# A change to a kernel

A Trainium2 kernel in raw Bass. Each change is traced through the code before it is run; then its result is given, and at the end why.

## The inputs

From the reference program:

~~~python
D_MODEL = 1024
BATCH = 1
SEQ = 512
DEPTH = 2
CHUNK = 64
Q_BLOCK = 128
N_MIXERS = 2
N_CONV_LAYERS = (DEPTH + 1) // 2
N_ATTN_LAYERS = DEPTH // 2
CONV_WIDTH = 31
N_HEADS = 8
HEAD_DIM = D_MODEL // N_HEADS // 2
V_DIM = 2 * HEAD_DIM
N_GROUPS = 4
EXPERTS_PER_GROUP = 8
N_EXPERTS = N_GROUPS * EXPERTS_PER_GROUP
TOP_K = 2
D_EXPERT = D_MODEL // 2
ROW_BLOCK = 256
EPS = 1e-6
kernel_name = "hybrid_conv_diffattn_hmoe"
_drawn_inputs = setup_inputs
def setup_inputs(seed: int = 0) -> dict:
    key = jax.random.key(seed)
    ks = iter(jax.random.split(key, 32))
    f32 = jnp.float32
    def nrm(shape, scale):
        return jax.random.normal(next(ks), shape, f32) * scale
    def gain(shape):
        return 1.0 + nrm(shape, 0.02)
    D, NC, NA = D_MODEL, N_CONV_LAYERS, N_ATTN_LAYERS
    return {
        "x": nrm((BATCH, SEQ, D), 1.0),
        "norm1_g": gain((DEPTH, D)),
        "norm2_g": gain((DEPTH, D)),
        "conv_w_in": nrm((NC, D, 2 * D), D ** -0.5),
        "conv_b_in": nrm((NC, 2 * D), 0.02),
        "conv_dw": nrm((NC, CONV_WIDTH, D), CONV_WIDTH ** -0.5),
        "conv_dw_b": nrm((NC, D), 0.02),
        "conv_ln_g": gain((NC, D)),
        "conv_ln_b": nrm((NC, D), 0.02),
        "conv_w_out": nrm((NC, D, D), D ** -0.5),
        "conv_b_out": nrm((NC, D), 0.02),
        "attn_w_qkv": nrm((NA, D, 3 * D), D ** -0.5),
        "attn_q_g": gain((NA, HEAD_DIM)),
        "attn_k_g": gain((NA, HEAD_DIM)),
        "attn_lq1": nrm((NA, HEAD_DIM), 0.1),
        "attn_lk1": nrm((NA, HEAD_DIM), 0.1),
        "attn_lq2": nrm((NA, HEAD_DIM), 0.1),
        "attn_lk2": nrm((NA, HEAD_DIM), 0.1),
        "attn_subln_g": gain((NA, V_DIM)),
        "attn_w_o": nrm((NA, D, D), D ** -0.5),
        "moe_w_grp": nrm((DEPTH, D, N_GROUPS), D ** -0.5),
        "moe_b_grp": nrm((DEPTH, N_GROUPS), 0.01),
        "moe_w_exp": nrm((DEPTH, D, N_EXPERTS), D ** -0.5),
        "moe_b_exp": nrm((DEPTH, N_EXPERTS), 0.01),
        "moe_w1": nrm((DEPTH, N_EXPERTS, D, D_EXPERT), D ** -0.5),
        "moe_w3": nrm((DEPTH, N_EXPERTS, D, D_EXPERT), D ** -0.5),
        "moe_w2": nrm((DEPTH, N_EXPERTS, D_EXPERT, D), D_EXPERT ** -0.5),
    }
def setup_inputs(seed=0):
    import zlib
    import numpy as np
    out = dict(_drawn_inputs(seed))
    spreads = {}
    factors = {'attn_q_g': 4.045,
     'attn_k_g': 3.078,
     'attn_lq1': 5.234,
     'attn_subln_g': 2.832,
     'moe_b_grp': 8.0,
     'moe_b_exp': 3.95}
    for name, (base, spread) in spreads.items():
        noise = np.random.default_rng([zlib.crc32(name.encode()), seed]).standard_normal(out[name].shape)
        drawn = base * np.exp(spread * noise) if base else spread * noise
        out[name] = __import__('jax').numpy.asarray(drawn.astype(out[name].dtype))
    for name, factor in factors.items():
        out[name] = (out[name] * factor).astype(out[name].dtype)
    return out
~~~

## The kernel

This version passes the check below. Parts that the changes do not touch are left out, as marked.

~~~python
import math
from contextlib import ExitStack
import concourse.bass as bass
from concourse import mybir
F32 = mybir.dt.float32
F16 = mybir.dt.float16
BF16 = mybir.dt.bfloat16
I32 = mybir.dt.int32
ALU = mybir.AluOpType
ACT = mybir.ActivationFunctionType
AX = mybir.AxisListType
P = 128
D = 1024
T = 512
NT = T // P
NC = D // P
EPS = 1e-6
TAPS = 31
TAP_BUFS = 3
# ... lines 20 to 23 left out
GROUPS = 4
PER_GROUP = 8
EXPERTS = GROUPS * PER_GROUP
D_EXPERT = 512
ROUTES = GROUPS + EXPERTS
# ... lines 29 to 37 left out
LAYERS = 2
MIX_UNITS = (6, 8)
MOE_UNITS = 3 * EXPERTS
FIRST = (0, MIX_UNITS[0] + MOE_UNITS)
ROUTE_LOADS = 16 * (12 + 6 * LAYERS)
LAMBDA_INIT = 0.8 - 0.6 * math.exp(-0.3 * 1)
def trunk(nc, x, norm1_g, norm2_g, conv_w_in, conv_b_in, conv_dw, conv_dw_b, conv_ln_g, conv_ln_b,
# ... lines 45 to 52 left out
    with ctx:
        x_res = sb("x_res", [P, NT, D])
        hT = sb("hT", [P, NC, T])
# ... lines 56 to 60 left out
        ident = sb("ident", [P, P])
        ones = sb("ones", [P, P])
# ... lines 63 to 70 left out
        eps = sb("eps", [P, 1])
# ... lines 72 to 75 left out
        norm_g = sb("norm_g", [P, 2 * LAYERS, NC])
        w_route = sb("w_route", [P, LAYERS, NC, ROUTES])
        b_route = sb("b_route", [1, LAYERS, ROUTES])
        chan = sb("chan", [P, NC, TAPS + 5])
# ... lines 80 to 84 left out
        gain_sb = sb("gain_sb", [P, LAYERS, NC])
# ... lines 86 to 90 left out
        banks2 = [ctx.enter_context(nc.psum_tensor(f"banks{2 * i}_{2 * i + 1}", [P, 2, 512], F32)) for i in range(4)]
        bank = [banks2[i // 2][:, i % 2, :] for i in range(8)]
        xn_dram = [nc.dram_tensor(f"xn_dram{l}", [2 * T, D // 2], F32, kind="Internal").ap() for l in range(LAYERS)]
        y_dram = [nc.dram_tensor(f"y_dram{l}", [2 * ASSIGN, D // 2], F32, kind="Internal").ap() for l in range(LAYERS)]
        def small_at(a, n=1):
            return small[:, a:a + n]
        ssq, std, rstd = small_at(0, NT), small_at(4, NT), small_at(8, NT)
        consts_ready, params_loaded, x_loaded = sem("consts_ready"), sem("params_loaded"), [sem(f"x_loaded{t}") for t in range(NT)]
        gain_loaded, route_loaded = sem("gain_loaded"), sem("route_loaded")
# ... lines 100 to 103 left out
        ssq_done, std_done, xn_done = sem("ssq_done"), sem("std_done"), sem("xn_done")
        xt_ready, xt_taken = sem("xt_ready"), sem("xt_taken")
        x_done = sem("x_done")
# ... lines 107 to 111 left out
        xn_stored, logits_ready, exp_in, exp_done = sem("xn_stored"), sem("logits_ready"), sem("exp_in"), sem("exp_done")
# ... lines 113 to 123 left out
        main = [{n: sem(f"{n}_main{l}") for n in names} for l in range(LAYERS)]
        over = [{n: sem(f"{n}_over{l}") for n in names} for l in range(LAYERS)]
        xe_loaded = [[sem(f"xe_loaded{l}_{s}") for s in range(2)] for l in range(LAYERS)]
        y_stored = [[sem(f"y_stored{l}_{s}") for s in range(2)] for l in range(LAYERS)]
        over_xe = [sem(f"over_xe{l}") for l in range(LAYERS)]
        over_y = [sem(f"over_y{l}") for l in range(LAYERS)]
        over_w = [sem(f"over_w{l}") for l in range(LAYERS)]
        over_w2 = [sem(f"over_w2{l}") for l in range(LAYERS)]
        at_copied = [sem(f"at_copied{l}") for l in range(LAYERS)]
        at_copied_over = [sem(f"at_copied_over{l}") for l in range(LAYERS)]
# ... lines 134 to 150 left out
        def w_chunks(n):
            return unit(n).rearrange("p (c n) -> p c n", c=NC)
        xn = area1[:].rearrange("p (t f) -> p t f", t=NT)
        sq_ct = area1[:].rearrange("p (c t) -> p c t", c=NC)
        uT = area2[:].rearrange("p (c t) -> p c t", c=NC)
        chan_rows = area3[0:TAPS + 5, 0:D]
        b_out = area3[0:1, 3072:3072 + D]
# ... lines 158 to 174 left out
        lg = r2(0, NT * ROUTES).rearrange("p (t r) -> p t r", t=NT)
# ... lines 176 to 211 left out
        junk = scratch[:, 4608:5632]
        pairs = [(h, b) for h in range(HEADS) for b in range(NT)]
        score = banks2[0]
        qk_bank = [bank[2], bank[3]]
        ss_bank = bank[4][:, 0:4 * NT]
        rs_bank = [bank[4], bank[1]]
        v_bank, aT_bank, o_bank = bank[5], bank[6], bank[7]
# ... lines 219 to 233 left out
        N_PRE = (0, 2)
        N_MOE = (1, 3)
        @block.sync
        def _(sp):
            def load_unit(dst, halves, done):
                for h in range(2):
                    sp.dma_start(dst[h], halves[h]).then_inc(done, 16)
# ... lines 241 to 244 left out
            def mix_unit(n, src):
                load_unit(chunk_halves(unit(n)), src, unit_loaded[n % RING])
            def moe_weights(l, freed, meanwhile):
                n0 = FIRST[l] + MIX_UNITS[l]
# ... lines 249 to 253 left out
                def load_expert_unit(i, s):
                    src = expert_units(i * 2 + s // 3)[s % 3]
                    load_unit(flat_halves(unit(n0 + s)), src, unit_loaded[(n0 + s) % RING])
# ... lines 257 to 266 left out
                def over_tile(j):
                    e = sp.value_load(ctl[0:1, bass.ds(j + 1, 1)], min_val=0, max_val=EXPERTS - 1)
                    for k, w in enumerate(expert_units(e)):
                        load_unit(flat_halves(unit(n0 + MOE_UNITS + k)), w, over_w[l] if k < 2 else over_w2[l])
# ... lines 271 to 280 left out
            for t in range(NT):
                sp.dma_start(x_res[:, t, :], x[0, t * P:(t + 1) * P, :]).then_inc(x_loaded[t], 16)
                if t == 0:
                    sp.dma_start(norm_g[:, 0, :], norm1_g[0].rearrange("(h p j) -> p h j", h=2, j=4)).then_inc(gain_loaded, 16)
            mix_unit(0, cols_dram(w_in, 0))
            mix_unit(1, cols_dram(w_in, D))
# ... lines 287 to 290 left out
            sp.dma_start(b_out, conv_b_out).then_inc(params_loaded, 16)
            mix_unit(2, cols_dram(w_in, 512))
            mix_unit(3, cols_dram(w_in, D + 512))
            for n in range(2):
                mix_unit(4 + n, rows_dram(w_out, n * 512))
            for n, g in ((1, norm2_g[0]), (2, norm1_g[1]), (3, norm2_g[1])):
                sp.dma_start(norm_g[:, n, :], g.rearrange("(h p j) -> p h j", h=2, j=4)).then_inc(route_loaded, 16)
            for s, (lo, vec) in enumerate(((0, attn_q_g), (64, attn_q_g), (0, attn_k_g), (64, attn_k_g))):
                sp.dma_start(qk_g[lo:lo + 64, s // 2:s // 2 + 1], vec[0].rearrange("(p o) -> p o", o=1)).then_inc(route_loaded, 16)
            sp.dma_start(sub_g[:], attn_subln_g[0].rearrange("(p o) -> p o", o=1)).then_inc(route_loaded, 16)
            for s, vec in enumerate((attn_lq1, attn_lk1, attn_lq2, attn_lk2)):
                sp.dma_start(lam_in[:, s, :], vec.to_broadcast([P, HEAD_DIM])).then_inc(route_loaded, 16)
            for l in range(LAYERS):
                for h in range(2):
                    rows = lambda w: w[l].rearrange("(h p j) n -> p h j n", h=2, j=4)[:, h]
                    sp.dma_start(w_route[:, l, 4 * h:4 * h + 4, 0:GROUPS], rows(moe_w_grp)).then_inc(route_loaded, 16)
                    sp.dma_start(w_route[:, l, 4 * h:4 * h + 4, GROUPS:ROUTES], rows(moe_w_exp)).then_inc(route_loaded, 16)
                sp.dma_start(b_route[:, l, 0:GROUPS], moe_b_grp[l:l + 1, :]).then_inc(route_loaded, 16)
                sp.dma_start(b_route[:, l, GROUPS:ROUTES], moe_b_exp[l:l + 1, :]).then_inc(route_loaded, 16)
            n0 = FIRST[1]
            w_qkv, w_o = attn_w_qkv[0], attn_w_o[0]
            qkv_cols = (0, D, 2 * D, 512, D + 512, 2 * D + 512)
            done = main[0]
            def last_qkv():
                for n in range(3, 6):
                    sp.wait_ge(done["up_ready" if n < 5 else "y_ready"], EXPERTS)
                    mix_unit(n0 + n, cols_dram(w_qkv, qkv_cols[n]))
# ... lines 318 to 321 left out
            for n in range(3):
                mix_unit(n0 + n, cols_dram(w_qkv, qkv_cols[n]))
            sp.wait_ge(qk_ready, 8)
            for n in range(2):
                mix_unit(n0 + 6 + n, rows_dram(w_o, n * 512))
            moe_weights(1, [(v_ready, 4), (qk_ready, 15), (qk_ready, 16), (v_ready, 8)] + [(mix_ready, 16)] * 2,
                        lambda: None)
            for t in range(NT):
                sp.wait_ge(x_done, 12 + t + 1)
                sp.dma_start(out[0, t * P:(t + 1) * P, :], x_res[:, t, :]).then_inc(out_stored, 16)
            sp.wait_ge(out_stored, 16 * NT)
        @block.gpsimd
        def _(pool):
            g = nc.gpsimd
            linked = [0]
            def link(ins):
                linked[0] += 1
                ins.then_inc(pool_chain, 1)
                pool.wait_ge(pool_chain, linked[0])
            link(g.memset(ones[:], 1.0))
            link(g.memset(eps[:], EPS))
# ... lines 343 to 358 left out
            link(g.memset(ident[:], 0.0))
            link(g.affine_select(out=ident[:], in_=ident[:], compare_op=ALU.not_equal, fill=1.0, base=0,
# ... lines 361 to 366 left out
            for ct in range(NC):
                for w in range(1, POOL_TAPS):
# ... lines 369 to 372 left out
                    g.tensor_tensor(pacc[ct % 2], pacc[ct % 2], tap[(k - 1) % TAP_BUFS], ALU.add).then_inc(tap_added, 1)
# ... lines 374 to 422 left out
                g.memset(step_count[:, 0:1], 0.0).then_inc(moe_over, 1)
            moe_rows(0)
            moe_rows(1)
        @block.scalar
        def _(act):
            a = nc.scalar
            linked = [0]
            def link(ins):
                linked[0] += 1
# ... lines 432 to 446 stand in the diff
            act.wait_ge(chan_taken, 1)
            def gate(ct):
                act.wait_ge(glu_ready, ct + 1)
                a.activation(sg[ct % 2], bank[2 * (ct % 2) + 1][:], ACT.Sigmoid,
                             bias=chan[:, ct, TAPS + 4:TAPS + 5]).then_inc(gate_done, 1)
            gate(0)
            for ct in range(NC):
                act.wait_ge(u_done, ct + 1)
                if ct >= 2:
                    act.wait_ge(conv_done, ct - 1)
                for w in range(POOL_TAPS):
                    k = ct * (POOL_TAPS - 1) + w - 1
                    dst = pacc[ct % 2] if w == 0 else tap[k % TAP_BUFS]
                    if w >= 1 and k >= TAP_BUFS:
                        act.wait_ge(tap_added, k - TAP_BUFS + 1)
                    a.activation(dst, u_buf[ct % 2][:, w:w + T], ACT.Copy, scale=chan[:, ct, w:w + 1]).then_inc(tap_made, 1)
                    if w == POOL_TAPS // 2 and ct + 1 < NC:
                        gate(ct + 1)
                if ct >= 1:
                    squares(ct - 1)
            squares(NC - 1)
            act.wait_ge(ln_var, 1)
            a.activation(ln_r, ln_t, ACT.Sqrt, bias=eps[:]).then_inc(ln_std, 1)
            for ct in range(NC):
                act.wait_ge(ln_x, ct + 1)
                a.activation(uT[:, ct, :], uT[:, ct, :], ACT.Silu, bias=chan[:, ct, TAPS + 2:TAPS + 3],
# ... lines 473 to 480 stand in the diff
                act.wait_ge(exp_in, 2 * l + 1)
                a.activation(g_exp, g_dif, ACT.Exp).then_inc(exp_done, 1)
                act.wait_ge(exp_in, 2 * l + 2)
                a.activation(v4(4), v4(3), ACT.Exp).then_inc(exp_done, 1)
            def silu_of(sems, s, e1):
                act.wait_ge(sems["up_ready"], e1)
                a.activation(s_sb[s][SLOTS:P, :], bank[2 + s][0:SLOTS, :], ACT.Silu).then_inc(sems["silu_done"], 1)
            def take_y(sems, s, e1):
                act.wait_ge(sems["y_ready"], e1)
                a.activation(y_sb[s], bank[6 + s][:], ACT.Copy).then_inc(sems["y_taken"], 1)
# ... lines 491 to 503 left out
                    with act.Fori(0, n_over) as j:
                        silu_of(over[l], 0, j + 1)
                        take_y(over[l], 0, j + 1)
                for s in range(2):
                    act.wait_ge(y_stored[l][s], 16 * (EXPERTS // 2))
                act.wait_ge(moe_over, l + 1)
                for t in range(NT):
                    act.dma_start(y_in[t], y_dram[l][4 * t * P:4 * (t + 1) * P, :].rearrange("(p r) f -> p (r f)", r=4)
                                  ).then_inc(y_loaded[t], 16)
# ... lines 513 to 519 stand in the diff
                act.wait_ge(qk_ready, 2 * h + c + 1)
                a.activation(qk_sqb[c], qk_bank[c][:], ACT.Square).then_inc(qk_sq, 1)
                if h >= 1:
                    act.wait_ge(qk_done, 2 * h - 1 + c)
                a.activation(qk_g_sb[c], qk_bank[c][:], ACT.Copy, scale=qk_g[:, c:c + 1]).then_inc(qk_scaled, 1)
            def take_v(h):
                act.wait_ge(v_ready, h + 1)
                if h >= 2:
                    act.wait_ge(o_ready, 4 * (h - 1))
                a.activation(vh[h % 2].rearrange("p b f -> p (b f)"), v_bank[:], ACT.Copy).then_inc(v_done, 1)
            def probabilities(i):
# ... lines 531 to 535 left out
                for c in range(2):
                    a.activation(p_sb[i % 3][:, c, 0:W], score[:, c, 0:W], ACT.Exp, bias=mx[:, i, c:c + 1],
                                 accum_out=ps[:, i, c:c + 1]).then_inc(p_done, 1)
            def o_squares(h):
                for b in range(NT):
# ... lines 541 to 544 left out
                    a.activation(o_junk, oh[h % 2][:, b, :], ACT.Square, accum_out=o_ssq[:, i:i + 1]).then_inc(o_sq, 1)
# ... lines 546 to 551 left out
            for h, g, e in attention_steps():
# ... lines 553 to 572 left out
                if e is not None:
                    act.wait_ge(o_sq, NT * (e + 1))
                    cols = slice(NT * e, NT * (e + 1))
                    a.activation(o_std[:, cols], o_ssq[:, cols], ACT.Sqrt, bias=eps[:], scale=1.0 / P).then_inc(on_std, 1)
                if h is not None:
                    act.wait_ge(qk_ss, 2 * (h + 1))
                    a.activation(qk_std, ss_bank, ACT.Sqrt, bias=eps[:], scale=1.0 / HEAD_DIM).then_inc(qk_root, 1)
            route(1)
            act.wait_ge(lists_done, 2)
            experts(1)
        @block.vector
        def _(dve):
            v = nc.vector
            linked = [0]
            def link(ins):
# ... lines 588 to 612 stand in the diff
            v.memset(small_at(20), 0.0).then_inc(chan_taken, 1)
            def gated(ct):
                ub = u_buf[ct % 2]
                dve.wait_ge(gate_done, ct + 1)
                if ct >= 2:
                    dve.wait_ge(tap_made, (ct - 1) * POOL_TAPS)
                v.scalar_tensor_tensor(ub[:, PAD:PAD + T], bank[2 * (ct % 2)][:], chan[:, ct, TAPS + 3:TAPS + 4], sg[ct % 2],
                                       ALU.add, ALU.mult).then_inc(u_done, 1)
            gated(0)
            for ct in range(NC):
                ub = u_buf[ct % 2]
                dve.wait_ge(u_done, ct + 1)
                sums = (uT[:, ct, :], acc2)
                k0 = tap_count[0]
                for k, w in enumerate(range(POOL_TAPS, TAPS)):
# ... lines 628 to 630 left out
                    if k < 2:
                        ins = v.tensor_scalar(acc, ub[:, w:w + T], chan[:, ct, w:w + 1],
                                              chan[:, ct, TAPS:TAPS + 1] if k == 0 else 0.0, ALU.mult, ALU.add)
                    else:
                        ins = v.scalar_tensor_tensor(acc, ub[:, w:w + T], chan[:, ct, w:w + 1], acc, ALU.mult, ALU.add)
                    ins.then_inc(dve_taps, 1)
                tap_count[0] += TAPS - POOL_TAPS
                if ct + 1 < NC:
                    gated(ct + 1)
                dve.wait_ge(dve_taps, tap_count[0])
                link(v.tensor_tensor(uT[:, ct, :], uT[:, ct, :], acc2, ALU.add))
                dve.wait_ge(tap_added, (ct + 1) * (POOL_TAPS - 1))
                v.tensor_tensor(uT[:, ct, :], uT[:, ct, :], pacc[ct % 2], ALU.add).then_inc(conv_done, 1)
            dve.wait_ge(stats_ready, 1)
            link(v.tensor_scalar(ln_mu, bank[4][:], 1.0 / D, None, ALU.mult))
            link(v.tensor_tensor(ln_t, ln_mu, ln_mu, ALU.mult))
            link(v.scalar_tensor_tensor(ln_t, bank[5][:], 1.0 / D, ln_t, ALU.mult, ALU.subtract))
            v.tensor_scalar(ln_t, ln_t, 0.0, None, ALU.max).then_inc(ln_var, 1)
            dve.wait_ge(ln_std, 1)
            link(v.reciprocal(ln_r, ln_r))
            for ct in range(NC):
                link(v.tensor_tensor(uT[:, ct, :], uT[:, ct, :], ln_mu, ALU.subtract))
                v.tensor_tensor(uT[:, ct, :], uT[:, ct, :], ln_r, ALU.mult).then_inc(ln_x, 1)
            def add_mix(l):
                for t in range(NT):
                    for n in range(2):
# ... lines 657 to 670 stand in the diff
                grp = lg[:, :, 0:GROUPS]
                iota_g = iota_exp[:, 0:GROUPS].unsqueeze(1).to_broadcast([P, NT, GROUPS])
                iota_e = iota_exp[:].unsqueeze(1).to_broadcast([P, NT, EXPERTS])
                link(v.tensor_reduce(v4(0), grp, AX.X, ALU.max))
                link(v.tensor_tensor(g_dif, grp, bt(v4(0), GROUPS), ALU.subtract))
                v.tensor_scalar(g_eq, g_dif, 0.0, None, ALU.is_ge).then_inc(exp_in, 1)
                dve.wait_ge(exp_in, 2 * l + 1)
                link(v.tensor_scalar(g_cand, g_eq, -99.0, 99.0, ALU.mult, ALU.add))
                link(v.tensor_tensor(g_cand, g_cand, iota_g, ALU.add))
                link(v.tensor_reduce(v4(1), g_cand, AX.X, ALU.min))
                link(v.tensor_tensor(g_eq, iota_g, bt(v4(1), GROUPS), ALU.is_equal))
                link(v.tensor_scalar(g_eq, g_eq, BIG, -BIG, ALU.mult, ALU.add))
                for t in range(NT):
                    link(v.tensor_tensor(sel[:, t, :].rearrange("p (g e) -> p g e", g=GROUPS),
                                         lg[:, t, GROUPS:ROUTES].rearrange("p (g e) -> p g e", g=GROUPS),
                                         bt(g_eq[:, t, :], PER_GROUP), ALU.add))
                for k in range(2):
# ... lines 688 to 690 left out
                    link(v.tensor_scalar(tmp, tmp, -99.0, 99.0, ALU.mult, ALU.add))
                    link(v.tensor_tensor(tmp, tmp, iota_e, ALU.add))
                    link(v.tensor_reduce(v8(0)[:, k * NT:(k + 1) * NT], tmp, AX.X, ALU.min))
                    link(v.tensor_tensor(pick[k], iota_e, bt(v8(0)[:, k * NT:(k + 1) * NT], EXPERTS), ALU.is_equal))
                    if k == 0:
                        link(v.tensor_scalar(tmp, pick[0], -BIG, None, ALU.mult))
                        link(v.tensor_tensor(sel, sel, tmp, ALU.add))
                v.tensor_tensor(both, pick[0], pick[1], ALU.add).then_inc(picks_done, 1)
                v.tensor_tensor(v4(3), v4(5), v4(2), ALU.subtract).then_inc(exp_in, 1)
                dve.wait_ge(exp_done, 2 * l + 1)
                link(v.tensor_reduce(v4(6), g_exp, AX.X, ALU.add))
                dve.wait_ge(exp_done, 2 * l + 2)
                link(v.tensor_scalar(v4(7), v4(4), 1.0, None, ALU.add))
                link(v.tensor_tensor(v4(6), v4(6), v4(7), ALU.mult))
                link(v.reciprocal(gates[:, 0, :], v4(6)))
                link(v.tensor_tensor(gates[:, 1, :], gates[:, 0, :], v4(4), ALU.mult))
                dve.wait_ge(ranks_ready, l + 1)
                link(v.tensor_copy(rank, bank[4][:, 0:P].rearrange("p (t e) -> p t e", t=NT)))
                link(v.tensor_copy(count, bank[4][:, P:P + EXPERTS]))
                cmp_e = cmp.rearrange("p (e s) -> p e s", s=STEPS)
                link(v.tensor_tensor(cmp_e, bt(count, STEPS), steps[:].unsqueeze(1).to_broadcast([P, EXPERTS, STEPS]), ALU.is_gt))
                link(v.tensor_reduce(tiles_e, cmp_e, AX.X, ALU.add))
                link(v.tensor_tensor_scan(tiles_inc, ones[:, 0:EXPERTS], tiles_e, 0.0, ALU.mult, ALU.add))
                link(v.tensor_tensor(tiles_base, tiles_inc, tiles_e, ALU.subtract))
                oc = over_cmp[0:1, :].rearrange("p (j e) -> p j e", e=EXPERTS)
                link(v.tensor_tensor(oc, tiles_inc[0:1, :].unsqueeze(1).to_broadcast([1, OVER, EXPERTS]),
                                     iota_tile[0:1, 0:OVER].unsqueeze(2).to_broadcast([1, OVER, EXPERTS]), ALU.is_le))
                link(v.tensor_reduce(over_e[0:1, 1:OVER + 1], oc, AX.X, ALU.add))
                link(v.tensor_copy(over_e[0:1, 0:1], tiles_inc[0:1, EXPERTS - 1:EXPERTS]))
                link(v.tensor_scalar(ctl[:], over_e[0:1, :], float(EXPERTS), None, ALU.min))
                for k in range(2):
                    link(v.tensor_tensor(tmp, rank, pick[k], ALU.mult))
                    link(v.tensor_reduce(v8(1)[:, k * NT:(k + 1) * NT], tmp, AX.X, ALU.add))
                    link(v.tensor_tensor(tmp, pick[k], tiles_base.unsqueeze(1).to_broadcast([P, NT, EXPERTS]), ALU.mult))
                    link(v.tensor_reduce(v8(2)[:, k * NT:(k + 1) * NT], tmp, AX.X, ALU.add))
                cmp_a = cmp[:, 0:2 * NT * STEPS].rearrange("p (a s) -> p a s", s=STEPS)
                link(v.tensor_tensor(cmp_a, bt(v8(1), STEPS), steps[:].unsqueeze(1).to_broadcast([P, 2 * NT, STEPS]), ALU.is_ge))
                link(v.tensor_reduce(v8(3), cmp_a, AX.X, ALU.add))
                link(v.scalar_tensor_tensor(v8(4), v8(3), -float(SLOTS), v8(1), ALU.mult, ALU.add))
                link(v.tensor_scalar(v8(0), v8(0), 99.0, None, ALU.add))
                link(v.scalar_tensor_tensor(v8(5), v8(3), float(EXPERTS - 1), v8(2), ALU.add, ALU.add))
                link(v.tensor_tensor(v8(5), v8(5), v8(0), ALU.subtract))
                link(v.scalar_tensor_tensor(v8(5), v8(3), 0.0, v8(5), ALU.is_gt, ALU.mult))
                link(v.tensor_tensor(v8(5), v8(5), v8(0), ALU.add))
                link(v.tensor_tensor(hot_slot, iota_slot[:].unsqueeze(1).to_broadcast([P, 2 * NT, P]), bt(v8(4), P), ALU.is_equal))
                link(v.tensor_tensor(hot_tile, iota_tile[:].unsqueeze(1).to_broadcast([P, 2 * NT, TILES]), bt(v8(5), TILES), ALU.is_equal))
                v.tensor_tensor(hot_tile, hot_tile, bt(assign1[:].rearrange("p k t -> p (k t)"), TILES), ALU.mult).then_inc(hot_done, 1)
                dve.wait_ge(lists_ready, l + 1)
                link(v.tensor_scalar(list_pad, bank[4][:, 256:256 + TILES], 0.0, FAR, ALU.is_equal, ALU.mult))
                link(v.tensor_scalar(list_f, bank[4][:, 256:256 + TILES], 2.0, half_m2[:], ALU.mult, ALU.add))
                link(v.tensor_tensor(rows_out[:], list_f, list_pad, ALU.add))
# ... lines 742 to 744 left out
            def take_xT(l, sems, s, e1):
                n = N_MOE[l]
                dve.wait_ge(sems["xT_ready"], e1)
                v.tensor_tensor(xeT[s].rearrange("p j h k -> p (j h) k"),
                                bank[s][:].rearrange("p (c k) -> p c k", k=SLOTS),
                                gain_jh[n], ALU.mult).then_inc(sems["xT_taken"], 1)
            def hidden(sems, s, e1):
                dve.wait_ge(sems["silu_done"], e1)
                v.tensor_tensor(h_sb[s], s_sb[s][SLOTS:P, :], bank[2 + s][SLOTS:P, :], ALU.mult).then_inc(sems["h_done"], 1)
                dve.wait_ge(sems["hid_ready"], e1)
                v.tensor_copy(hidT[s].rearrange("p j k -> p (j k)"), bank[4 + s][:, 0:256]).then_inc(sems["hid_taken"], 1)
            gain_jh = {}
            for l in range(LAYERS):
                n = N_MOE[l]
                g8 = gain_sb[:, l, :]
                gain_jh[n] = g8.unsqueeze(2).to_broadcast([P, NC, SLOTS])
            def experts(l):
# ... lines 762 to 765 left out
                            take_xT(l, m, 1 - s, i * 2 + (s + 2))
                        hidden(m, s, i * 2 + (s + 1))
                take_xT(l, m, 0, 1)
                with dve.Fori(0, EXPERTS // 2 - 1) as i:
                    pair(i, False, False)
                pair(EXPERTS // 2 - 1, False, True)
                n_over = dve.value_load(ctl[0:1, 0:1], min_val=0, max_val=OVER)
                with dve.If(n_over > 0):
                    with dve.Fori(0, n_over) as j:
# ... lines 775 to 780 stand in the diff
                                                     x_res[:, t, :], ALU.mult, ALU.add)
                        if k == 0:
                            link(ins)
                        else:
                            ins.then_inc(x_done, 1)
            dve.wait_ge(route_loaded, ROUTE_LOADS)
            for l in range(LAYERS):
                link(v.tensor_copy(gain_sb[:, l, :].rearrange("p (j h) -> p j h", h=2),
                                   norm_g[:, 2 * l + 1, :].rearrange("p (h j) -> p j h", h=2)))
# ... lines 790 to 795 stand in the diff
                link(v.tensor_tensor(lam_in[:, 2 * c, :], lam_in[:, 2 * c, :], lam_in[:, 2 * c + 1, :], ALU.mult))
                ins = v.tensor_reduce(lam_t[:, c:c + 1], lam_in[:, 2 * c, :], AX.X, ALU.add)
                if c == 0:
# ... lines 799 to 805 stand in the diff
            def maxima(i):
                W = P * (pairs[i][1] + 1)
                dve.wait_ge(s_ready, i + 1)
                v.tensor_reduce(mx[:, i, :], score[:, :, 0:W], AX.X, ALU.max, negate=True).then_inc(m_done, 1)
            def combine(i):
                W = P * (pairs[i][1] + 1)
                dve.wait_ge(p_done, 2 * i + 2)
                v.reciprocal(o_r[:, i:i + 1], ps[:, i, 0:1])
                link(v.reciprocal(r1c[:, i:i + 1], ps[:, i, 1:2]))
                link(v.tensor_scalar(r1c[:, i:i + 1], ps[:, i, 0:1], r1c[:, i:i + 1], neg_lam, ALU.mult, ALU.mult))
                if i >= 2:
                    dve.wait_ge(aT_ready, i - 1)
                v.scalar_tensor_tensor(a_sb[i % 2][:, 0:W], p_sb[i % 3][:, 1, 0:W], r1c[:, i:i + 1],
                                       p_sb[i % 3][:, 0, 0:W], ALU.mult, ALU.add).then_inc(a_done, 1)
            def take_o(i):
                h, b = pairs[i]
                dve.wait_ge(o_ready, i + 1)
                v.tensor_scalar(oh[h % 2][:, b, :], o_bank[:, 0:P], o_r[:, i:i + 1], None, ALU.mult).then_inc(o_done, 1)
            def norm_qk(h, c):
                dve.wait_ge(qk_rs_ready, 2 * h + c + 1)
                v.tensor_tensor((qT, kT)[c][h % 2], qk_g_sb[c], rs_bank[c][:], ALU.mult).then_inc(qk_done, 1)
            for h, g, e in attention_steps():
# ... lines 828 to 840 left out
                if h is not None:
                    dve.wait_ge(qk_root, h + 1)
                    link(v.reciprocal(qk_rs, qk_std))
                    for c in range(2):
                        v.tensor_copy(qk_rs_wide[c].rearrange("p (k f) -> p k f", f=HEAD_DIM),
                                      qk_rs[:, 2 * NT * c:2 * NT * (c + 1)].unsqueeze(2).to_broadcast([P, 2 * NT, HEAD_DIM])
                                      ).then_inc(qk_rec, 1)
                if e is not None:
                    dve.wait_ge(on_std, e + 1)
                    cols = slice(NT * e, NT * (e + 1))
                    link(v.reciprocal(o_rn[:, cols], o_std[:, cols]))
                    v.tensor_tensor(oh[e % 2], oh[e % 2], o_rn[:, cols].unsqueeze(2).to_broadcast([P, NT, P]),
                                    ALU.mult).then_inc(on_done, 1)
# ... lines 854 to 856 left out
                    take_o(i + 3)
                if h is not None:
                    norm_qk(h, 1)
                if e is not None:
                    dve.wait_ge(oT_ready, e + 1)
                    v.tensor_scalar(oT[:, e, :], aT_bank[:], sub_g[:], None, ALU.mult).then_inc(oT_done, 1)
            add_mix(1)
            route(1)
            experts(1)
# ... lines 866 to 888 stand in the diff
                last = nc.tensor.transpose(bank[5][:, ct * R:(ct + 1) * R], chan_rows[:, ct * P:(ct + 1) * P], ident[0:R, 0:R])
            last.then_inc(chan_ready, 1)
            def stats(ct):
                pe.wait_ge(sq_done, ct + 1)
                mm(bank[4][:], ones[:], uT[:, ct, :], start=ct == 0, stop=ct == NC - 1)
                return mm(bank[5][:], ones[:], sq_ct[:, ct, :], start=ct == 0, stop=ct == NC - 1)
            pe.wait_ge(xt_taken, 8)
            pe.wait_ge(chan_taken, 1)
            for ct in range(NC):
# ... lines 898 to 903 left out
                project(bank[2 * (ct % 2)][:], w_chunks(ua), hT, cols)
                last = project(bank[2 * (ct % 2) + 1][:], w_chunks(ug), hT, cols)
                last.then_inc(glu_ready, 1)
                if ct >= 3:
                    stats(ct - 3)
            stats(NC - 3)
            stats(NC - 2)
            stats(NC - 1).then_inc(stats_ready, 1)
            def mix_out(l, n0, src, bias):
                for n in range(2):
                    loaded(pe, n0 + n)
# ... lines 915 to 943 stand in the diff
                        mm(bank[4][:, t * EXPERTS:(t + 1) * EXPERTS], ones16[:] if u < t else before16[:], both[:, u, :],
                           start=u == 0, stop=u == t)
                for u in range(NT):
                    last = mm(bank[4][:, P:P + EXPERTS], ones16[:], both[:, u, :], start=u == 0, stop=u == NT - 1)
                last.then_inc(ranks_ready, 1)
                pe.wait_ge(hot_done, l + 1)
                for a in range(2 * NT):
                    last = mm(bank[4][:, 256:256 + TILES], hot_slot[:, a, :], hot_tile[:, a, :], start=a == 0, stop=a == 2 * NT - 1)
                last.then_inc(lists_ready, 1)
            def rows_T(sems, s):
                for j in range(4):
                    last = nc.tensor.transpose(bank[s][:, j * P:(j + 1) * P], xe[s][:, j:j + 509:4], ident[:])
                last.then_inc(sems["xT_ready"], 1)
            def up(sems, s, w1u, w3u, e1):
                pe.wait_ge(sems["xT_taken"], e1)
                w1c, w3c = w_chunks(w1u), w_chunks(w3u)
                for h in range(2):
                    for j in range(4):
                        c = 4 * h + j
                        for q, w in ((0, w1c), (1, w3c)):
                            last = mm(bank[2 + s][q * SLOTS:(q + 1) * SLOTS, :], xeT[s][:, j, h, :], w[:, c, :],
                                      start=c == 0, stop=c == NC - 1)
                return last
            def hid_T(sems, s, e1):
                pe.wait_ge(sems["h_done"], e1)
                alone(pe)
                for j in range(4):
                    last = nc.tensor.transpose(bank[4 + s][:, j * SLOTS:(j + 1) * SLOTS], h_sb[s][:, j:j + 509:4],
                                               ident[0:SLOTS, 0:SLOTS])
                last.then_inc(sems["hid_ready"], 1)
            def down(sems, s, w2u, e1):
                pe.wait_ge(sems["hid_taken"], e1)
                w2c = unit(w2u).rearrange("p (j n) -> p j n", j=4)
                for j in range(4):
                    for q in range(2):
                        last = mm(bank[6 + s][q * SLOTS:(q + 1) * SLOTS, :], hidT[s][:, j, :], w2c[:, j, q * 512:(q + 1) * 512],
                                  start=j == 0, stop=j == 3)
                return last
            def experts(l):
                m = main[l]
                n0 = FIRST[l] + MIX_UNITS[l]
                def pair(i, first, last_pair):
                    for s in range(2):
                        w1u, w3u, w2u = n0 + 3 * s, n0 + 3 * s + 1, n0 + 3 * s + 2
# ... lines 988 to 1006 left out
                n1 = n0 + MOE_UNITS
                with pe.If(n_over > 0):
                    with pe.Fori(0, n_over) as j:
                        o = over[l]
                        pe.wait_ge(over_xe[l], j * 16 + 16)
                        rows_T(o, 0)
                        pe.wait_ge(over_w[l], j * 64 + 64)
                        up(o, 0, n1, n1 + 1, j + 1).then_inc(o["up_ready"], 1)
                        hid_T(o, 0, j + 1)
                        pe.wait_ge(over_w2[l], j * 32 + 32)
                        down(o, 0, n1 + 2, j + 1).then_inc(o["y_ready"], 1)
# ... lines 1018 to 1024 stand in the diff
                u = n0 + 3 * (h // 4) + c
                if half == 0:
                    loaded(pe, u)
                    if h >= 1:
                        pe.wait_ge(qk_scaled, 2 * h - 1 + c)
                for k in range(4 * half, 4 * half + 4):
                    last = mm(qk_bank[c][:], w_chunks(u)[:, k, (h % 4) * P:(h % 4 + 1) * P], hT[:, k, :], start=k == 0, stop=k == NC - 1)
                if half == 1:
                    last.then_inc(qk_ready, 1)
            def sum_squares(h, c):
# ... lines 1035 to 1037 left out
                for t in range(NT):
                    k = 2 * (NT * c + t)
                    last = mm(ss_bank[:, k:k + 2], qk_sqb[c][:, t * P:(t + 1) * P], halves[:, 0:HEAD_DIM + 1:HEAD_DIM],
                              start=True, stop=True)
                last.then_inc(qk_ss, 1)
            def spread_rs(h, c):
# ... lines 1044 to 1046 left out
                for t in range(NT):
                    last = mm(rs_bank[c][:, t * P:(t + 1) * P], qk_rs_wide[c][:, t * P:(t + 1) * P], ident[:], start=True, stop=True)
                last.then_inc(qk_rs_ready, 1)
            def v_half(h, half):
                u = n0 + 3 * (h // 4) + 2
# ... lines 1052 to 1055 left out
                for t in (2 * half, 2 * half + 1):
                    for k in range(NC):
                        last = mm(v_bank[:, t * P:(t + 1) * P], hT[:, k, t * P:(t + 1) * P],
                                  w_chunks(u)[:, k, (h % 4) * P:(h % 4 + 1) * P], start=k == 0, stop=k == NC - 1)
                if half == 1:
                    last.then_inc(v_ready, 1)
            def scores(i):
# ... lines 1063 to 1068 left out
                for c in range(2):
                    lo, hi = c * HEAD_DIM, (c + 1) * HEAD_DIM
                    mm(score[:, c, 0:W], qT[h % 2][lo:hi, b * P:(b + 1) * P], kT[h % 2][lo:hi, 0:W], start=True, stop=False,
                       skip_group_check=True)
                for c in range(2):
                    last = mm(score[:, c, W - CHUNK:W], mask_row[:], mask_col[:], start=False, stop=True,
                              skip_group_check=True)
                last.then_inc(s_ready, 1)
            def transposed(i):
# ... lines 1078 to 1083 left out
                for k in range(b + 1):
                    last = nc.tensor.transpose(aT_bank[:, k * P:(k + 1) * P], a_sb[i % 2][:, k * P:(k + 1) * P], ident[:])
                last.then_inc(aT_ready, 1)
            def weighted(i):
# ... lines 1088 to 1093 left out
                for k in range(b + 1):
                    last = mm(o_bank[:, 0:P], aT[i % 2][:, k * P:(k + 1) * P], vh[h % 2][:, k, :], start=k == 0, stop=k == b)
                last.then_inc(o_ready, 1)
            def output_T(e):
# ... lines 1098 to 1100 left out
                for b in range(NT):
                    last = nc.tensor.transpose(aT_bank[:, b * P:(b + 1) * P], oh[e % 2][:, b, :], ident[:])
# ... lines 1103 to 1142 left out
            mix_out(1, n0 + 6, oT, False)
# ... lines 1144 to 1149 left out
def kernel(**inputs):
# ... lines 1151 to 1159 left out
    args.append(nc.dram_tensor("out_x", (1, T, D), F32, kind="ExternalOutput").ap())
    trunk(nc, *args)
    return run_bass_kernel_spmd(nc, [arrays], core_ids=[0]).results[0]["out_x"]
~~~

## The check

Each version is built for the chip and then run in the instruction-level simulator with its race detector on. The run must end, and the outputs must be finite and agree with the reference within bounds. A version can fail by a data race, a semaphore race, a deadlock, NaN or inf, wrong values, a read of memory that it has not written, or a refusal by the build. The simulator fills memory that was never written with NaN and refuses most reads of bytes that still belong to an earlier tile.

## Change 1, to the kernel above

~~~diff
--- before.py
+++ after.py
@@ -432,15 +432,15 @@
                 ins.then_inc(act_chain, 1)
                 act.wait_ge(act_chain, linked[0])
             act.wait_ge(consts_ready, 1)
-            def norm_stats(n):
-                for t in range(NT):
-                    if n == 0:
-                        act.wait_ge(x_loaded[t], 16)
-                    else:
-                        act.wait_ge(x_done, 4 * (n - 1) + t + 1)
-                    link(a.activation(junk, x_res[:, t, :], ACT.Square, accum_out=ssq[:, t:t + 1]))
-                    a.activation(std[:, t:t + 1], ssq[:, t:t + 1], ACT.Sqrt, bias=eps[:], scale=1.0 / D).then_inc(std_done, 1)
-            norm_stats(N_PRE[0])
+            def norm_stats(n, t):
+                if n == 0:
+                    act.wait_ge(x_loaded[t], 16)
+                else:
+                    act.wait_ge(x_done, 4 * (n - 1) + t + 1)
+                link(a.activation(junk, x_res[:, t, :], ACT.Square, accum_out=ssq[:, t:t + 1]))
+                a.activation(std[:, t:t + 1], ssq[:, t:t + 1], ACT.Sqrt, bias=eps[:], scale=1.0 / D).then_inc(std_done, 1)
+            for t in range(NT):
+                norm_stats(N_PRE[0], t)
             def squares(ct):
                 act.wait_ge(conv_done, ct + 1)
                 a.activation(sq_ct[:, ct, :], uT[:, ct, :], ACT.Square).then_inc(sq_done, 1)
@@ -473,8 +473,8 @@
                              scale=chan[:, ct, TAPS + 1:TAPS + 2]).then_inc(ln_done, 1)
             def route(l):
                 n = N_MOE[l]
-                norm_stats(n)
                 for t in range(NT):
+                    norm_stats(n, t)
                     act.wait_ge(xn_done, 4 * n + t + 1)
                     act.dma_start(xn_dram[l][2 * t * P:2 * (t + 1) * P, :].rearrange("(p h) f -> p h f", h=2),
                                   xn[:, t, :].rearrange("p (h f) -> p h f", h=2)).then_inc(xn_stored, 16)
@@ -513,7 +513,8 @@
             route(0)
             act.wait_ge(lists_done, 1)
             experts(0)
-            norm_stats(N_PRE[1])
+            for t in range(NT):
+                norm_stats(N_PRE[1], t)
             act.wait_ge(lam_sum, 1)
             a.activation(lam_t[:, 2:4], lam_t[:, 0:2], ACT.Exp).then_inc(lam_exp, 1)
             def qk_square(h, c):
@@ -588,25 +589,24 @@
                 linked[0] += 1
                 ins.then_inc(dve_chain, 1)
                 dve.wait_ge(dve_chain, linked[0])
-            def build_hT(n):
-                def take(t):
-                    for h in range(2):
-                        m = 8 * n + 2 * t + h
-                        dve.wait_ge(xt_ready, m + 1)
-                        v.tensor_tensor(hT[:, 4 * h:4 * h + 4, t * P:(t + 1) * P],
-                                        bank[6 + h][:].rearrange("p (j t) -> p j t", j=4),
-                                        norm_g[:, n, 4 * h:4 * h + 4].unsqueeze(2).to_broadcast([P, 4, P]),
-                                        ALU.mult).then_inc(xt_taken, 1)
-                for t in range(NT):
-                    dve.wait_ge(std_done, 4 * n + t + 1)
-                    link(v.reciprocal(rstd[:, t:t + 1], std[:, t:t + 1]))
-                    v.tensor_scalar(xn[:, t, :], x_res[:, t, :], rstd[:, t:t + 1], None, ALU.mult).then_inc(xn_done, 1)
-                    if t >= 1:
-                        take(t - 1)
-                take(NT - 1)
+            def normalise(n, t):
+                dve.wait_ge(std_done, 4 * n + t + 1)
+                link(v.reciprocal(rstd[:, t:t + 1], std[:, t:t + 1]))
+                v.tensor_scalar(xn[:, t, :], x_res[:, t, :], rstd[:, t:t + 1], None, ALU.mult).then_inc(xn_done, 1)
+            def take_hT(n, t):
+                for h in range(2):
+                    dve.wait_ge(xt_ready, 8 * n + 2 * t + h + 1)
+                    v.tensor_tensor(hT[:, 4 * h:4 * h + 4, t * P:(t + 1) * P],
+                                    bank[6 + h][:].rearrange("p (j t) -> p j t", j=4),
+                                    norm_g[:, n, 4 * h:4 * h + 4].unsqueeze(2).to_broadcast([P, 4, P]),
+                                    ALU.mult).then_inc(xt_taken, 1)
             dve.wait_ge(consts_ready, 1)
             dve.wait_ge(gain_loaded, 16)
-            build_hT(N_PRE[0])
+            for t in range(NT):
+                normalise(N_PRE[0], t)
+                if t >= 1:
+                    take_hT(N_PRE[0], t - 1)
+            take_hT(N_PRE[0], NT - 1)
             tap_count = [0]
             dve.wait_ge(chan_ready, 1)
             link(v.tensor_copy(chan[:], bank[5][:, 0:NC * (TAPS + 5)].rearrange("p (c r) -> p c r", c=NC)))
@@ -657,14 +657,16 @@
                         k = 8 * l + 2 * t + n
                         dve.wait_ge(mix_ready, k + 1)
                         xs = x_res[:, t, n * 512:(n + 1) * 512]
-                        ins = v.tensor_tensor(xs, xs, bank[n][:], ALU.add)
+                        ins = v.tensor_tensor(xs, xs, bank[k % 4][:], ALU.add)
                         if n == 0:
                             link(ins)
+                            if t >= 1:
+                                take_hT(N_MOE[l], t - 1)
                         else:
                             ins.then_inc(x_done, 1)
+                    normalise(N_MOE[l], t)
+                take_hT(N_MOE[l], NT - 1)
             def route(l):
-                n = N_MOE[l]
-                build_hT(n)
                 bt = lambda ap, k: ap.unsqueeze(2).to_broadcast([P, ap.shape[1], k])
                 dve.wait_ge(logits_ready, l + 1)
                 link(v.tensor_copy(lg, bank[5][:, 0:NT * ROUTES].rearrange("p (t r) -> p t r", t=NT)))
@@ -775,6 +777,10 @@
                         take_xT(l, over[l], 0, j + 1)
                         hidden(over[l], 0, j + 1)
                 for t in range(NT):
+                    if l + 1 < LAYERS and t >= 2:
+                        normalise(N_PRE[l + 1], t - 2)
+                        if t >= 3:
+                            take_hT(N_PRE[l + 1], t - 3)
                     dve.wait_ge(y_loaded[t], 16 * (l + 1))
                     for k in range(2):
                         ins = v.scalar_tensor_tensor(x_res[:, t, :], y_in[t][:, k * D:(k + 1) * D], gates[:, k, t:t + 1],
@@ -790,6 +796,10 @@
             add_mix(0)
             route(0)
             experts(0)
+            for t in range(NT - 2, NT):
+                normalise(N_PRE[1], t)
+                take_hT(N_PRE[1], t - 1)
+            take_hT(N_PRE[1], NT - 1)
             link(v.tensor_scalar(qk_g[:, 0:1], qk_g[:, 0:1], HEAD_DIM ** -0.5, None, ALU.mult))
             link(v.tensor_scalar(sub_g[:], sub_g[:], 1.0 - LAMBDA_INIT, None, ALU.mult))
             for c in range(2):
@@ -799,7 +809,6 @@
                     link(ins)
                 else:
                     ins.then_inc(lam_sum, 1)
-            build_hT(N_PRE[1])
             dve.wait_ge(lam_exp, 1)
             link(v.tensor_tensor(neg_lam, lam_t[:, 3:4], lam_t[:, 2:3], ALU.subtract))
             link(v.tensor_scalar(neg_lam, neg_lam, -LAMBDA_INIT, None, ALU.add))
@@ -866,23 +875,23 @@
         @block.tensor
         def _(pe):
             mm = nc.tensor.matmul
-            def build_hT(n):
-                for t in range(NT):
-                    pe.wait_ge(xn_done, 4 * n + t + 1)
-                    for h in range(2):
-                        m = 8 * n + 2 * t + h
-                        if m >= 2:
-                            pe.wait_ge(xt_taken, m - 1)
-                        for j in range(4):
-                            last = nc.tensor.transpose(bank[6 + h][:, j * P:(j + 1) * P],
-                                                       xn[:, t, h * 512 + j:h * 512 + j + 509:4], ident[:])
-                        last.then_inc(xt_ready, 1)
+            def transpose_xn(n, t):
+                pe.wait_ge(xn_done, 4 * n + t + 1)
+                for h in range(2):
+                    m = 8 * n + 2 * t + h
+                    if m >= 2:
+                        pe.wait_ge(xt_taken, m - 1)
+                    for j in range(4):
+                        last = nc.tensor.transpose(bank[6 + h][:, j * P:(j + 1) * P],
+                                                   xn[:, t, h * 512 + j:h * 512 + j + 509:4], ident[:])
+                    last.then_inc(xt_ready, 1)
             def project(dst, w, src, cols, start=True, stop=True):
                 for c in range(NC):
                     last = mm(dst, w[:, c, cols], src[:, c, :], start=start and c == 0, stop=stop and c == NC - 1)
                 return last
             pe.wait_ge(consts_ready, 1)
-            build_hT(N_PRE[0])
+            for t in range(NT):
+                transpose_xn(N_PRE[0], t)
             pe.wait_ge(params_loaded, 16 * 6)
             R = TAPS + 5
             for ct in range(NC):
@@ -915,29 +924,34 @@
                 for t in range(NT):
                     for n in range(2):
                         k = 8 * l + 2 * t + n
-                        if t >= 1:
-                            pe.wait_ge(x_done, 8 * l + t)
+                        dst = bank[k % 4]
+                        if t >= 2:
+                            pe.wait_ge(x_done, 8 * l + t - 1)
                         for c in range(NC):
                             if t == 0 and n == 0:
                                 pe.wait_ge((ln_done, oT_done)[l], c + 1)
-                            last = mm(bank[n][:], src[:, c, t * P:(t + 1) * P], w_chunks(n0 + n)[:, c, :],
+                            last = mm(dst[:], src[:, c, t * P:(t + 1) * P], w_chunks(n0 + n)[:, c, :],
                                       start=c == 0, stop=c == NC - 1 and not bias)
                         if bias:
-                            last = mm(bank[n][:], ones[0:1, :], b_out[:, n * 512:(n + 1) * 512], start=False, stop=True)
+                            last = mm(dst[:], ones[0:1, :], b_out[:, n * 512:(n + 1) * 512], start=False, stop=True)
                         last.then_inc(mix_ready, 1)
-            mix_out(0, 4, uT, True)
+                        if t >= 1 and n == 0:
+                            transpose_xn(N_MOE[l], t - 1)
+                        if t >= 1 and n == 1:
+                            logits(l, t - 1)
+                transpose_xn(N_MOE[l], NT - 1)
+                logits(l, NT - 1)
+            def logits(l, t):
+                if l == 0 and t == 0:
+                    pe.wait_ge(route_loaded, ROUTE_LOADS)
+                dst = bank[5][:, t * ROUTES:(t + 1) * ROUTES]
+                pe.wait_ge(xt_taken, 8 * N_MOE[l] + 2 * t + 2)
+                for c in range(NC):
+                    mm(dst, hT[:, c, t * P:(t + 1) * P], w_route[:, l, c, :], start=c == 0, stop=False)
+                last = mm(dst, ones[0:1, :], b_route[:, l, :], start=False, stop=True)
+                if t == NT - 1:
+                    last.then_inc(logits_ready, 1)
             def route(l):
-                n = N_MOE[l]
-                build_hT(n)
-                if l == 0:
-                    pe.wait_ge(route_loaded, ROUTE_LOADS)
-                for t in range(NT):
-                    dst = bank[5][:, t * ROUTES:(t + 1) * ROUTES]
-                    pe.wait_ge(xt_taken, 8 * n + 2 * t + 2)
-                    for c in range(NC):
-                        mm(dst, hT[:, c, t * P:(t + 1) * P], w_route[:, l, c, :], start=c == 0, stop=False)
-                    last = mm(dst, ones[0:1, :], b_route[:, l, :], start=False, stop=True)
-                last.then_inc(logits_ready, 1)
                 pe.wait_ge(picks_done, l + 1)
                 for t in range(NT):
                     for u in range(t + 1):
@@ -1018,7 +1032,8 @@
             route(0)
             pe.wait_ge(lists_done, 1)
             experts(0)
-            build_hT(N_PRE[1])
+            for t in range(NT):
+                transpose_xn(N_PRE[1], t)
             n0 = FIRST[1]
             pe.wait_ge(xt_taken, 8 * (N_PRE[1] + 1))
             def qk_half(h, c, half):
~~~

### Trace

1. The hunks, in order:
   - ScalarE `norm_stats` takes one tile; it touches `junk`, `ssq`, `std`, `std_done`. `route` calls it inside its tile loop. The N_PRE[1] pass becomes a loop.
   - VectorE `build_hT` splits into `normalise` (`rstd`, `xn`, `xn_done`) and `take_hT` (banks 6 and 7, `hT`, `xt_taken`).
   - VectorE `add_mix` reads `bank[k % 4]` instead of `bank[n]` and now holds the N_MOE normalise/take calls. `route` loses its `build_hT`.
   - VectorE `experts` weaves in N_PRE[1] tiles 0 and 1. Tiles 2 and 3 follow `experts(0)`. The later `build_hT(N_PRE[1])` goes.
   - TensorE `build_hT` becomes `transpose_xn(n, t)`, with a loop for N_PRE[0].
   - TensorE `mix_out` writes `bank[k % 4]`, waits on `x_done` from t=2, and calls `transpose_xn` and a new `logits`. The line `mix_out(0, 4, uT, True)` is removed. `route` starts at `picks_done`.
   - TensorE N_PRE[1] becomes a loop.

2. ScalarE statistics. For n=0 the order is the same four tiles, with `x_loaded[t]` at 16. For n=1, `route(0)` runs `norm_stats(1, 0)`, which waits `x_done` >= 1, and then waits `xn_done` >= 5. For tile 3 the values are `x_done` >= 4 and `xn_done` >= 8. VectorE `normalise(1, 0)` needs `std_done` >= 5, which the first call supplies before ScalarE turns to `xn_done`. There is no cycle between these two.

3. Bank rotation. k = 8l + 2t + n, so t=0 uses banks 0 and 1, t=1 uses 2 and 3, t=2 uses 0 and 1, and t=3 uses 2 and 3. Does `x_done` >= 8l + t - 1 cover the reuse? At l=0, t=2 it is 1, the value after tile 0's second add. At t=3 it is 2, the value after tile 1. At l=1 it is 9 and 10, following four increments each from mix 0, experts 0 and the start of mix 1. The n=0 add is linked before the n=1 add, so one count covers both banks. VectorE indexes with the same k. The rotation matches on both sides.

4. The intended interleave, assuming `mix_out(l)` runs. TensorE at t=1: mix n=0, `transpose_xn(N_MOE[l], 0)`, mix n=1, `logits(l, 0)`. VectorE: add t=0 twice, normalise 0, add t=1 n=0, `take_hT(0)`, add t=1 n=1. The transpose needs `xn_done` from normalise 0, which precedes anything from t=1. `logits(l, 0)` waits `xt_taken` >= 8n + 2, which `take_hT(0)` supplies after mix_ready for t=1 n=0. In the last trip both sides finish tile 3 after their loops. This order has no cycle.

5. Banks 5, 6 and 7 in that interleave. Logits groups open and close one after another on TensorE, in disjoint 36-column ranges of bank 5. By the Trainium skill's PSUM page, a new group's first matmul clears bits and not data, so finished columns survive. VectorE reads bank 5 only after `logits_ready`. Transposes at m wait `xt_taken` >= m - 1, the taking of the same bank's previous contents. These accesses are ordered.

6. Names. `mix_out` uses `logits` before the textual `def logits`. Python resolves it when `mix_out` is called, so a call after the definition finds it. The call `mix_out(1, n0 + 6, oT, False)` comes much later.

7. Who calls `mix_out` for layer 0? The old file had `mix_out(0, 4, uT, True)` directly between `def mix_out` and `def route`. The hunk removes it, and its added lines hold only the body of `mix_out`, `logits` and the head of `route`. Could the call sit in another hunk? The next TensorE hunk is `@@ -1018,7 +1032,8 @@`: its first context line is `route(0)`, and line 1017, just above, is `down(o, 0, n1 + 2, j + 1)...`, inside `experts`. Nothing precedes `route(0)` there.

8. Could the header arithmetic hide a line? The hunk says 34 new lines. Counting: 20 lines through the two tail calls of `mix_out`, 10 for `logits`, and 4 for `def route` with its first three lines, which makes 34. The following hunk is displaced by 14 = 9 + 5, so no other insertion lies between. The omitted lines 988 to 1006 are interior to `experts`, untouched, and bounded by its own lines on both sides. The layer-0 call is gone.

9. Consequence on TensorE. After `stats(NC - 1).then_inc(stats_ready, 1)` the next executed statement is `route(0)`, whose first instruction is `pe.wait_ge(picks_done, 1)`. No layer-0 output projection, N_MOE[0] transpose or logits is issued, and `mix_ready` stays 0.

10. Consequence on VectorE. After the layer norm loop it runs `add_mix(0)`. At t=0, n=0, k=0 it executes `dve.wait_ge(mix_ready, k + 1)`, needing 1. The only incrementer is `last.then_inc(mix_ready, 1)` in `mix_out`, first reached now for layer 1, behind TensorE's `route(0)` and `experts(0)`. `picks_done` is incremented by VectorE in `route(0)`, after `add_mix(0)`. So TensorE waits for VectorE and VectorE waits for TensorE, on every schedule.

11. The other engines. ScalarE finishes the Silu loop and stops in `norm_stats(1, 0)` at `x_done` >= 1, which only `add_mix` raises first. The output stores on the sync queue need `x_done` >= 13. None of them can raise `mix_ready` or `picks_done`.

12. Could another fault be met before the stop? Up to `stats_ready` the N_PRE[0] work has the old order: normalise t, take t-1 on VectorE, tiles 0 to 3 on TensorE. No new buffer use comes earlier.

13. The experts interleave, for completeness. At t=2 VectorE runs `normalise(2, 0)`, needing `std_done` >= 9; ScalarE can give it from `x_done` >= 5, already reached after tile 0. At t=3 it runs `normalise(2, 1)` and takes tile 0, whose transpose TensorE issues after `experts(0)`. The tail handles normalise 2, take 1, normalise 3, take 2, take 3. The counts fit. Whether `xn` in `area1` overlaps `y_in` is decided in omitted lines, and that point is never reached.

14. Weighing. The rotation and interleaving counts close, and the `area1` question stays open but lies behind the stop. The missing layer-0 `mix_out` call leaves `mix_ready` at 0 and blocks TensorE, VectorE and ScalarE with certainty. The forecast is a deadlock at TensorE's `picks_done` wait against VectorE's `mix_ready` wait.

Verdict before the run: it deadlocks (chance of passing: 2 in 100).

### Result

The version deadlocked.

~~~text
DeadlockException: Deadlock detected!
simulate(): machine quiescent with 45 timeline(s) still parked — deadlock:
  core 0 I-112: parked on SemWait { wait: SyncWait { sync_type: semaphore, id: 138, ant_name: Some("mix_ready"), wait_mode: sem_ge_imm, wait_value: Some(8), wait_reg: None }, receive_overhead_ns: 0 }
  core 0 I-1344: parked on SemWait { wait: SyncWait { sync_type: semaphore, id: 123, ant_name: Some("x_done"), wait_mode: sem_ge_imm, wait_value: Some(1), wait_reg: None }, receive_overhead_ns: 8 }
  core 0 I-2420: parked on SemWait { wait: SyncWait { sync_type: semaphore, id: 138, ant_name: Some("mix_ready"), wait_mode: sem_ge_imm, wait_value: Some(1), wait_reg: None }, receive_overhead_ns: 7 }
  core 0 I-3748: parked on SemWait { wait: SyncWait { sync_type: semaphore, id: 143, ant_name: Some("picks_done"), wait_mode: sem_ge_imm, wait_value: Some(1), wait_reg: None }, receive_overhead_ns: 29 }
[cut]
~~~

## Trying a fix

Steps 7 to 10 found it: the change deleted `mix_out(0, 4, uT, True)`. The message's `mix_ready` at 1 is VectorE's wait, its `picks_done` at 1 TensorE's. A repair must restore that call after `def logits`, which it now uses, and before `route(0)`.

~~~diff
--- before.py
+++ after.py
@@ -952,4 +952,5 @@
                 if t == NT - 1:
                     last.then_inc(logits_ready, 1)
+            mix_out(0, 4, uT, True)
             def route(l):
                 pe.wait_ge(picks_done, l + 1)
~~~

With the call back, TensorE raises `mix_ready` to 8 before `route(0)`, so `add_mix(0)` can proceed; the interleave then closes as step 4 counts. VectorE's `route_loaded` wait precedes `add_mix(0)`, so `norm_g` is present. The new risk is storage in left-out lines: `xn` is now written while `mix_out(1, ...)` still reads `oT`, and during the reads of `y_in`. The delay of two tiles likely respects `y_in`, so passing is favoured. Chance of passing: 85 in 100.

The patched version passed the check.

The run confirms that the restored call cures the deadlock and that the change's interleave passes the check; the patched version was not run on a chip. The call is one the old kernel made, so no order beyond the need is added and no part of the change is given up. The forecast's remark that the delay likely respects `y_in` guesses at left-out lines. The printed code shows no second place to mend.

## Why change 1 failed

A wait whose only increments lie behind it in a cycle never ends; this follows from the code. In the old kernel the direct call between `def mix_out` and `def route` put layer 0's increments of `mix_ready` ahead of TensorE's wait on `picks_done`. A chip would hang too: the Trainium skill's page on debugging hangs names unsatisfiable semaphore waits as a cause.

The trace in hindsight. Step 7 decided it by finding no layer-0 call. Step 8 confirmed this by counting 34 lines and a displacement of 14, and steps 9 and 10 drew the consequence.

In step 5, "VectorE reads bank 5 only after `logits_ready`" holds only inside the interleave that the step names. Elsewhere VectorE also reads bank 5 for `chan` after `chan_ready`, for the variance after `stats_ready`, and in `hidden` with s = 1 after `hid_ready`. The first two precede `ln_done`, and the reads in `hidden` follow their own layer's logits, so nothing in the outcome changes.

Step 5 is wrong on one point for layer 1: the `xt_taken` wait is not always for "the taking of the same bank's previous contents". Before the transposes at m = 24 and 25, banks 6 and 7 served the attention as `aT_bank` and `o_bank`. The wait on `oT_done` in `mix_out` covers the last read of bank 6, and the wait on `xn_done` in `transpose_xn` covers the last read of bank 7, in `take_o`, which precedes `add_mix(1)` on VectorE. The deadlock comes earlier, so the outcome is the same.

Step 3 is loose in one count: mix 0 and experts 0 add four to `x_done` each, which makes 8, but before the waits for 9 and 10 the start of mix 1 has to add only one and two. The values 9 and 10 themselves are right.

Step 13 left the `area1` overlap to omitted lines. The patched version keeps the same interleave and passed, so the simulator found no fault in it.

To carry over. When a change moves work into a helper and removes the lines between two definitions, list every call of that helper before and after, per layer. A call site lost on one engine can leave the waits of the others unmet.
